# A change to a kernel

A Trainium2 kernel in raw Bass for eight cores. Each change is traced through the code before it is run; then its result is given, and at the end why.

## The inputs

From the reference program:

~~~python
D_MODEL = 2048
BATCH = 1
SEQ = 512
DEPTH = 1
CHUNK = 64
MEM_LEN = 256
D_MIX = D_MODEL
D_A = D_MIX // 2
D_B = D_MIX - D_A
A_HEADS = 8
A_HEAD_DIM = D_A // A_HEADS
SGU_BLOCK = 128
POOL_WINDOWS = (2, 4, 8, 16)
B_GROUPS = len(POOL_WINDOWS)
B_GROUP_DIM = D_B // B_GROUPS
D_IN = 2 * D_A + D_B
XATTN_HEADS = 4
XATTN_HEAD_DIM = D_MODEL // XATTN_HEADS
PEER_HEADS = 8
PEER_N_KEYS = 128
PEER_N_EXPERTS = PEER_N_KEYS * PEER_N_KEYS
PEER_TOPK = 16
PEER_D_KEY = 256
PEER_HALF = PEER_D_KEY // 2
PEER_TOKEN_BLOCK = 128
EPS = 1e-6
kernel_name = "hybrid_sgu_pool_peer_block"
_drawn_inputs = setup_inputs
def setup_inputs(seed: int = 0) -> dict:
    key = jax.random.key(seed)
    ks = jax.random.split(key, 24)
    f32 = jnp.float32
    D = D_MODEL
    def nrm(k, shape, scale):
        return jax.random.normal(k, shape, f32) * scale
    def gain(k, shape):
        return 1.0 + 0.05 * jax.random.normal(k, shape, f32)
    return {
        "x": nrm(ks[0], (BATCH, SEQ, D), 1.0),
        "mem": nrm(ks[1], (BATCH, MEM_LEN, D), 1.0),
        "g_mix": gain(ks[2], (DEPTH, D)),
        "w_in": nrm(ks[3], (DEPTH, D, D_IN), D ** -0.5),
        "sgu_ln_g": gain(ks[4], (DEPTH, D_A)),
        "sgu_ln_b": nrm(ks[5], (DEPTH, D_A), 0.02),
        "sgu_w": nrm(ks[6], (DEPTH, A_HEADS, SGU_BLOCK, SGU_BLOCK), 0.5 * SGU_BLOCK ** -0.5),
        "sgu_b": gain(ks[7], (DEPTH, A_HEADS, SGU_BLOCK)),
        "pool_w": nrm(ks[8], (DEPTH, B_GROUPS, B_GROUP_DIM, B_GROUP_DIM), B_GROUP_DIM ** -0.5),
        "pool_scale": 0.5 + 0.05 * jax.random.normal(ks[9], (DEPTH, D_B), f32),
        "w_out": nrm(ks[10], (DEPTH, D_MIX, D), D_MIX ** -0.5),
        "g_xattn": gain(ks[11], (DEPTH, D)),
        "g_mem": gain(ks[12], (DEPTH, D)),
        "xattn_w_q": nrm(ks[13], (DEPTH, D, D), D ** -0.5),
        "xattn_w_kv": nrm(ks[14], (DEPTH, D, 2 * D), D ** -0.5),
        "xattn_w_o": nrm(ks[15], (DEPTH, D, D), D ** -0.5),
        "g_peer": gain(ks[16], (DEPTH, D)),
        "peer_w_query": nrm(ks[17], (DEPTH, D, PEER_HEADS * PEER_D_KEY), D ** -0.5),
        "peer_sub_keys": nrm(ks[18], (DEPTH, PEER_HEADS, 2, PEER_N_KEYS, PEER_HALF), PEER_HALF ** -0.5),
        "peer_u": nrm(ks[19], (DEPTH, PEER_N_EXPERTS, D), D ** -0.5),
        "peer_v": nrm(ks[20], (DEPTH, PEER_N_EXPERTS, D), 0.7),
        "g_final": gain(ks[21], (D,)),
    }
def setup_inputs(seed=0):
    import zlib
    import numpy as np
    out = dict(_drawn_inputs(seed))
    spreads = {}
    factors = {'sgu_ln_b': 2.915, 'g_xattn': 2.706}
    for name, (base, spread) in spreads.items():
        noise = np.random.default_rng([zlib.crc32(name.encode()), seed]).standard_normal(out[name].shape)
        drawn = base * np.exp(spread * noise) if base else spread * noise
        out[name] = __import__('jax').numpy.asarray(drawn.astype(out[name].dtype))
    for name, factor in factors.items():
        out[name] = (out[name] * factor).astype(out[name].dtype)
    return out
~~~

## The kernel

This version passes the check below. Parts that the changes do not touch are left out, as marked.

~~~python
from contextlib import ExitStack
import concourse.bass as bass
from concourse import mybir
F32 = mybir.dt.float32
U32 = mybir.dt.uint32
ALU = mybir.AluOpType
ACT = mybir.ActivationFunctionType
AX = mybir.AxisListType.X
P = 128
D = 2048
KT = D // P
CORES = 8
SEQ = 512
TOK = SEQ // CORES
WIN = 2 * TOK
M = 256
MT = M // P
DA = 1024
NA = DA // P
XH = 4
HT = KT // XH
PH = 8
PAIRS = PH // 2
NK = 128
TOPK = 16
NE = NK * NK
TILES = PAIRS * TOPK
EPS = 1e-6
SCALE = float(D // XH) ** -0.5
LOWEST = -3.4e38
ONE = 16384
FOUR = 4
SETS = TILES // FOUR
HALF = TILES // 2
GROUP, SHIFT = 8, 64
LATE = ONE + HALF * P
COLS = 512
BLOCK = 4
STAGES = (("v", 2, 4), ("pool", 2, 4), ("u", 2, 4), ("out", 4, 4), ("q", 4, 4), ("key", 16, 1),
          ("val", 4, 4), ("o", 4, 4), ("query", 4, 4))
FIRST, GROUPS, UNIT = {}, [], []
# ... lines 42 to 47 left out
N_UNITS = len(UNIT)
ENDS = {last: e for e, (_, _, last) in enumerate(GROUPS)}
FOLD0 = 4
RAW = 15
ZSLOTS = 3
GRAW = 7
SLOTS = ZSLOTS + GRAW + 1
TAIL = 4
C_GMIX, C_GX, C_GMEM, C_GPEER, C_PSC, C_LNG, C_LNB, C_IOTA = 0, 16, 32, 48, 64, 72, 80, 88
C_ID = 104
C_FOLD = C_ID + P
C_DUP = C_FOLD + TOK
C_ONE = C_DUP + P
N_CONST = C_ONE + P
R_WIN, R_OWN, R_N2, R_N3, R_LN, R_FIN = range(6)
def hybrid_block(nc, wts, x_win, mem_f, const, sgu_w, sgu_b, band, pool_w, keys, g_fin, peer_u, peer_v, out):
    KB = 1024
    base = [(nc.sbuf_base + 127) // 128 * 128]
    def region(nbytes):
        at_ = base[0]
        base[0] += (nbytes + 31) // 32 * 32
        return at_
    def at(name, shape, dt, offset):
        return nc.alloc_sbuf_tensor_at(name, shape, dt, offset=offset)
# ... lines 72 to 103 left out
    oa = at("oa", [P, TILES, P], F32, r_raw + GRAW * 8 * KB)
# ... lines 105 to 124 left out
    ob_c2 = at("ob_c2", [P, TOPK, P], F32, r_op)
# ... lines 126 to 128 left out
    ob = at("ob", [P, 2, FOUR, P], F32, r_ysb)
# ... lines 130 to 140 left out
    iota = at("iota", [P, P], F32, region(4 * P))
    pcol = at("pcol", [P, 2], F32, region(32))
    r_use = [r_a + 12 * KB]
    def by_use(name, dt=F32, sets=()):
        r_use[0] += 4 * TILES * (2 if sets else 1)
        assert r_use[0] <= r_a + 16 * KB
        return at(name, [P, *sets, TILES], dt, r_use[0] - 4 * TILES * (2 if sets else 1))
    own, both, other, below, twin, kept = [by_use(name) for name in ("own", "both", "other", "below", "twin", "kept")]
    token, expert, dropped, gone, second = [by_use(name) for name in ("token", "expert", "dropped", "gone", "second")]
    token_u, v_idx = by_use("token_u", U32), by_use("v_idx", U32)
    ab = by_use("ab", F32, (2,))
# ... lines 152 to 165 left out
    best = at("best", [P, PAIRS, TOPK], F32, region(256))
    idx = at("idx", [P, PAIRS, TOPK], U32, region(256))
    gate = at("gate", [P, PAIRS, TOPK], F32, region(256))
    gsum = at("gsum", [P, 3, PAIRS], F32, region(64))
    dots = at("dots", [P, PAIRS, TOPK], F32, region(256))
    coef = at("coef", [P, PAIRS, TOPK], F32, region(256))
# ... lines 172 to 178 left out
    def gains(c, n, shape):
        a = cst[:, c:c + n].rearrange("p (k a) -> p k a", a=1)
        return a.to_broadcast(shape)
    ctx = ExitStack()
    with ctx:
        ps_g = [ctx.enter_context(nc.psum_tensor(f"ps_g{n}", [P, 512], F32)) for n in range(2)]
        ps_t = [ctx.enter_context(nc.psum_tensor(f"ps_t{n}", [P, 512], F32)) for n in range(2)]
        ps_x = [ctx.enter_context(nc.psum_tensor(f"ps_x{n}", [P, 512], F32)) for n in range(3)]
        ps_s = ctx.enter_context(nc.psum_tensor("ps_s", [P, 512], F32))
        second_ps = [ps_x[2], ps_s]
        def sem(name):
            return ctx.enter_context(nc.semaphore(name))
# ... lines 191 to 194 left out
        cst_in, mix_in, memf_in, key_in, gfin_in, gfin_ps, gfin_ok = (
            sem("cst_in"), sem("mix_in"), sem("memf_in"), sem("key_in"), sem("gfin_in"), sem("gfin_ps"), sem("gfin_ok"))
        x_in = sem("x_in")
        xg_ok, xsq_ok, h_init = sem("xg_ok"), sem("xsq_ok"), sem("h_init")
        st_ps, ms_ok, rt_ok, r_ok = sem("st_ps"), sem("ms_ok"), sem("rt_ok"), sem("r_ok")
        v_norm, sgu_ps, sgu_y, band_ps, ypool_ok, pool_ps = (
            sem("v_norm"), sem("sgu_ps"), sem("sgu_y"), sem("band_ps"), sem("ypool_ok"), sem("pool_ps"))
        u_ok, mix_ok = sem("u_ok"), sem("mix_ok")
        h_ok, hg_ok, sq_ok, sq_ps = sem("h_ok"), sem("hg_ok"), sem("sq_ok"), sem("sq_ps")
        q_ok, val_ok = sem("q_ok"), sem("val_ok")
        memt_ps, memt_ok, msq_ok, spread_ok, mem_ps, row_ok = (
            sem("memt_ps"), sem("memt_ok"), sem("msq_ok"), sem("spread_ok"), sem("mem_ps"), sem("row_ok"))
        tk_ok = sem("tk_ok")
        sc_ps, mx_ok, ex_ok, pn_ok, pT_ps, pT_ok = (
            sem("sc_ps"), sem("mx_ok"), sem("ex_ok"), sem("pn_ok"), sem("pT_ps"), sem("pT_ok"))
        z_ps, z_ok = sem("z_ps"), sem("z_ok")
        qy_ok, qs_ps, qs_ok = sem("qy_ok"), sem("qs_ps"), sem("qs_ok")
        tm_ps, tm_ok = sem("tm_ps"), sem("tm_ok")
        top_ok, best_ok, idx_ok = sem("top_ok"), sem("best_ok"), sem("idx_ok")
        rows_in = [sem(f"rows_in{n}") for n in range(SLOTS)]
        dot_ok, gate_ok, gelu_ok, add_ok, fc_ok = (
            sem("dot_ok"), sem("gate_ok"), sem("gelu_ok"), sem("add_ok"), sem("fc_ok"))
        iota_ok, nab_ok, dist_ok, oa_ok1, ob_ok, at_ps, oat_ok, ob_used = (
            sem("iota_ok"), sem("nab_ok"), sem("dist_ok"), sem("oa_ok1"), sem("ob_ok"), sem("at_ps"), sem("oat_ok"), sem("ob_used"))
        drops_ok, drops_ps = sem("drops_ok"), sem("drops_ps")
        sums_ok, use_ok, late_ok = sem("sums_ok"), sem("use_ok"), sem("late_ok")
        tab_ok, lk_ps, lk_ok, vix_ok, gone_ok = sem("tab_ok"), sem("lk_ps"), sem("lk_ok"), sem("vix_ok"), sem("gone_ok")
        ob1_ok, cb_ok, cb_used, cd_ok, cd_used, c2_ps, c2_ok = (
            sem("ob1_ok"), sem("cb_ok"), sem("cb_used"), sem("cd_ok"), sem("cd_used"), sem("c2_ps"), sem("c2_ok"))
        fin_ps, fsq_ok, fss_ps, fg_ok, od_ok, oa_ok, o_st, o_st1 = (
            sem("fin_ps"), sem("fsq_ok"), sem("fss_ps"), sem("fg_ok"), sem("od_ok"), sem("oa_ok"), sem("o_st"), sem("o_st1"))
        chain = sem("chain")
        block = ctx.enter_context(nc.Block())
        L_MEM = FIRST["q"] + 3
        L_KEY = [FIRST["key"] + 8 * p + 7 for p in range(2)]
        L_O = FIRST["query"] - 1
        L_QY = [FIRST["query"] + 4 * i + 3 for i in range(PAIRS)]
        def folded(i):
            name, g, _ = GROUPS[FOLD0 + i]
            return {"u": (u_ok, g + 1), "out": (h_ok, g + 1), "q": (q_ok, g + 1), "key": (tk_ok, g + 1),
                    "val": (val_ok, g + 1), "o": (h_ok, 4 + g + 1), "query": (qy_ok, g + 1)}[name]
        @block.sync
        def _(sp):
            def load_unit(u):
                if u >= RAW:
                    sp.wait_ge(unit_done, u - RAW + 1)
                sp.dma_start(w_raw[:, u % RAW].rearrange("p k n -> p (k n)"), wts[u]).then_inc(w_landed[u % RAW], 16)
# ... lines 242 to 263 left out
        def _(pool):
            def gather(n):
# ... lines 266 to 269 left out
                else:
                    pool.wait_ge(vix_ok, j // HALF + 1)
                if n < ZSLOTS:
                    pool.wait_ge(unit_done, FIRST["o"])
# ... lines 274 to 277 left out
                if n >= SLOTS:
                    done = n - SLOTS
                    if done < TILES:
                        pool.wait_ge(dot_ok, done + 1)
                    else:
                        pool.wait_ge(add_ok, done - TILES + 1)
                if n < TILES:
                    pool.indirect_dma_start(slot[n % SLOTS], None, peer_u,
# ... lines 286 to 299 left out
        def _(act):
            def root(n, t):
                act.wait_ge(ms_ok, n)
                act.activation(t, t, ACT.Sqrt).then_inc(rt_ok, 1)
            def evacuate(e):
# ... lines 305 to 308 left out
                if name == "v":
                    act.wait_ge(r_ok, 1)
                    act.activation(v_tm[:, cols], src, ACT.Gelu, scale=rst[:, R_WIN:R_WIN + 1]).then_inc(y_ok, 1)
                    return
                if name == "pool":
# ... lines 314 to 322 left out
                act.activation(ysb[:, e % 2], src, ACT.Copy,
                               scale=1.0 if r is None else rst[:, r:r + 1]).then_inc(y_ok, 1)
            def operand(e):
                name, g, _ = GROUPS[e]
                four = slice(BLOCK * g, BLOCK * g + BLOCK)
                act.wait_ge(t_ok, e - FOLD0 + 1)
                src = ps_t[e % 2][:, 0:BLOCK * TOK].rearrange("p (k t) -> p k t", t=TOK)
                if name == "q":
                    act.activation(op[0][:, four], src, ACT.Copy).then_inc(q_ok, 1)
                else:
                    act.activation(op[1][:, four], src, ACT.Copy).then_inc(val_ok, 1)
            def queries(i, e):
                act.wait_ge(t_ok, e - FOLD0 + 1)
                if i:
                    act.wait_ge(qs_ps, i)
                act.activation(qy[:, :, :, :], ps_t[e % 2][:, 0:BLOCK * TOK].rearrange("p (a s t) -> p s a t", a=2, s=2),
                               ACT.Copy).then_inc(qy_ok, 1)
            def query_scores(i):
                act.wait_ge(qs_ps, i + 1)
                if i == 0:
                    act.wait_ge(r_ok, 5)
                else:
                    act.wait_ge(top_ok, i)
                for a in range(2):
                    half = slice(a * TOK, (a + 1) * TOK)
                    act.activation(s_w[half].rearrange("p s n -> p (s n)"), ps_x[a][half, 0:2 * NK], ACT.Copy,
                                   scale=rst[half, R_N3:R_N3 + 1]).then_inc(qs_ok, 1)
            def gelu_u(g):
                act.wait_ge(t_ok, g + 1)
                act.activation(u_fm[:, BLOCK * g:BLOCK * g + BLOCK],
                               ps_t[g % 2][:, 0:BLOCK * TOK].rearrange("p (k t) -> p k t", t=TOK),
                               ACT.Gelu).then_inc(u_ok, 1)
            def memory_squares(m):
                act.wait_ge(memt_ok, 4 * m + 4)
                if m:
                    act.wait_ge(msq_ok, m)
                act.activation(mem_sq[:, :], memt[:, m], ACT.Square, accum_out=mst[:, m:m + 1]).then_inc(msq_ok, 1)
            def exps(p):
                act.wait_ge(mx_ok, p + 1)
                act.activation(prob[:, p], prob[:, p], ACT.Exp, bias=soft[:, 0, p:p + 1], scale=SCALE,
                               accum_out=soft[:, 1, p:p + 1]).then_inc(ex_ok, 1)
            def prob_copy(p):
                act.wait_ge(pT_ps, p + 1)
                act.activation(probT[:, p], ps_x[1][:, 0:M].rearrange("p (m c) -> p m c", m=MT), ACT.Copy).then_inc(pT_ok, 1)
            def token_major(c):
                act.wait_ge(tm_ps, c + 1)
                cols = slice(c * COLS, c * COLS + COLS)
                act.wait_ge(r_ok, 5)
                act.activation(n3[:, cols], ps_x[2][:, :], ACT.Copy, scale=rst[:, R_N3:R_N3 + 1]).then_inc(tm_ok, 1)
            act.wait_ge(cst_in, 16)
            for u in range(N_UNITS + TAIL):
# ... lines 374 to 400 left out
                        exps(p)
                    if u == L_KEY[p] + 3:
                        prob_copy(p)
                if u == L_O + 2:
                    root(5, rst[:, R_N3:R_N3 + 1])
                if 0 <= u - (L_O + 3) < 4:
                    token_major(u - (L_O + 3))
                if u - 2 in ENDS and GROUPS[ENDS[u - 2]][0] == "query":
                    query_scores(GROUPS[ENDS[u - 2]][1])
            def gelu_gate(i):
                act.wait_ge(best_ok, i + 1)
                act.activation(gate[:, i], best[:, i], ACT.Exp, bias=gsum[:, 0, i:i + 1],
                               accum_out=gsum[:, 1, i:i + 1]).then_inc(gate_ok, 1)
                act.wait_ge(dot_ok, TOPK * (i + 1))
                act.activation(coef[:, i], dots[:, i], ACT.Gelu).then_inc(gelu_ok, 1)
            def turned(s):
                act.wait_ge(at_ps, s + 1)
                act.activation(oat[:, FOUR * s:FOUR * s + FOUR], ps_t[s % 2][:, :].rearrange("p (n s) -> p n s", n=FOUR),
                               ACT.Copy).then_inc(oat_ok, 1)
            def one_hots(s):
                uses = range(FOUR * s, FOUR * s + FOUR)
                act.wait_ge(nab_ok, s // (SETS // PAIRS) + 1)
                if s:
                    act.wait_ge(oa_ok1, FOUR * s)
                    act.wait_ge(ob_ok, FOUR * s)
                for n in uses:
                    for a in range(2):
                        act.activation(dist[:, a, n % FOUR], iota[:, :], ACT.Abs, bias=nab[:, a, n:n + 1]).then_inc(dist_ok, 1)
                act.wait_ge(dist_ok, 2 * FOUR * (s + 1))
                for n in uses:
                    act.activation(oa[:, n], dist[:, 0, n % FOUR], ACT.Relu, bias=1.0, scale=-1.0).then_inc(oa_ok1, 1)
                if s >= 2:
                    act.wait_ge(ob_used, FOUR * (s - 1))
                for n in uses:
                    act.activation(ob[:, s % 2, n % FOUR], dist[:, 1, n % FOUR], ACT.Relu, bias=own[:, n:n + 1],
                                   scale=below[:, n:n + 1]).then_inc(ob_ok, 1)
            def gone_sums(s):
                i, uses = s // (SETS // PAIRS), range(FOUR * s, FOUR * s + FOUR)
                if s:
                    act.wait_ge(ob1_ok, FOUR * s)
                    act.wait_ge(cb_ok, FOUR * s)
                else:
                    act.wait_ge(oa_ok1, TILES)
                    act.wait_ge(ob_ok, TILES)
                for n in uses:
                    act.activation(dist[:, 0, n % FOUR], iota[:, :], ACT.Abs, bias=nab[:, 1, n:n + 1]).then_inc(dist_ok, 1)
                act.wait_ge(dist_ok, 2 * TILES + FOUR * (s + 1))
                for n in uses:
                    act.activation(dist[:, 1, n % FOUR], dist[:, 0, n % FOUR], ACT.Relu, bias=1.0, scale=-1.0).then_inc(ob1_ok, 1)
                act.wait_ge(ob1_ok, FOUR * (s + 1))
                act.wait_ge(gone_ok, i + 1)
                if s >= 2:
                    act.wait_ge(cb_used, FOUR * (s - 1))
                for n in uses:
                    act.activation(ob[:, s % 2, n % FOUR], dist[:, 1, n % FOUR], ACT.Copy, scale=gone[:, n:n + 1]).then_inc(cb_ok, 1)
            act.wait_ge(iota_ok, 1)
            for b in range(2):
                act.wait_ge(gfin_ps, b + 1)
                act.activation(gfin[:, b], ps_t[b][:, :], ACT.Copy).then_inc(gfin_ok, 1)
            for s in range(SETS):
                one_hots(s)
                if s:
                    turned(s - 1)
                if s == 11:
                    gelu_gate(0)
            turned(SETS - 1)
            act.wait_ge(ob_used, TILES)
            act.activation(tab[:, 0], ps_s[:, 0:P], ACT.Copy).then_inc(sums_ok, 1)
            act.activation(tab_late[:, :], ps_s[:, P:2 * P], ACT.Copy).then_inc(sums_ok, 1)
            gelu_gate(1)
            for s in range(SETS // 2):
                gone_sums(s)
            act.wait_ge(cb_used, HALF)
            act.activation(tab[:, 1], ps_t[0][:, 0:P], ACT.Copy).then_inc(tab_ok, 1)
            gelu_gate(2)
            gelu_gate(3)
            act.activation(fsum[:, 6:7], cst[:, C_ONE:C_ONE + 1], ACT.Sqrt)
            for b in range(2):
                act.wait_ge(fin_ps, b + 1)
                act.activation(out_sq[:, b], ps_g[b][:, :], ACT.Square, accum_out=fsum[:, b:b + 1]).then_inc(fsq_ok, 1)
            act.wait_ge(ms_ok, 6)
            act.activation(rst[:, R_FIN:R_FIN + 1], rst[:, R_FIN:R_FIN + 1], ACT.Sqrt).then_inc(rt_ok, 1)
            act.wait_ge(r_ok, 6)
            act.wait_ge(fg_ok, 2)
            act.activation(res[:, 1], res[:, 1], ACT.Copy, scale=rst[:, R_FIN:R_FIN + 1]).then_inc(oa_ok, 1)
# ... lines 486 to 489 left out
        def _(dve):
            links = [0]
            def link(ins):
                links[0] += 1
                ins.then_inc(chain, 1)
                dve.wait_ge(chain, links[0])
            def mean(t, src, width):
                return dve.tensor_scalar(t, src, 1.0 / width, EPS, ALU.mult, ALU.add).then_inc(ms_ok, 1)
            def inverse(n, t):
                dve.wait_ge(rt_ok, n)
                dve.reciprocal(t, t).then_inc(r_ok, 1)
# ... lines 501 to 523 left out
            def keyed(e):
                _, n, _ = GROUPS[e]
                head, g = n // 4, n % 4
                if head == 2:
                    dve.wait_ge(sc_ps, g + 1)
                dve.wait_ge(t_ok, e - FOLD0 + 1)
                dve.tensor_tensor(t_fm[:, BLOCK * g:BLOCK * g + BLOCK, head % 2],
                                  ps_t[e % 2][:, 0:BLOCK * TOK].rearrange("p (k t) -> p k t", t=TOK),
                                  gains(C_GMEM + BLOCK * g, BLOCK, [P, BLOCK, TOK]), ALU.mult).then_inc(tk_ok, 1)
            def layernorm_stats():
                dve.wait_ge(y_ok, 2)
                dve.bn_stats(ln_st[:, 0:6], v_tm[:, 0:512])
                link(dve.bn_stats(ln_st[:, 6:12], v_tm[:, 512:1024]))
                link(dve.bn_aggr(ln_st[:, 12:14], ln_st[:, 0:12]))
                dve.tensor_scalar(ln_st[:, 13:14], ln_st[:, 13:14], EPS, None, ALU.add).then_inc(ms_ok, 1)
            def layernorm():
                dve.wait_ge(rt_ok, 2)
                link(dve.reciprocal(rst[:, R_LN:R_LN + 1], ln_st[:, 13:14]))
                dve.tensor_scalar(v_tm[:, :], v_tm[:, :], ln_st[:, 12:13], rst[:, R_LN:R_LN + 1],
                                  ALU.subtract, ALU.mult).then_inc(v_norm, 1)
            def gated():
                gained = [P, NA, TOK]
                dve.wait_ge(mix_in, 64)
                dve.wait_ge(sgu_ps, 1)
                link(dve.tensor_tensor(yb[:, :, :], ps_x[2][:, :].rearrange("p (k t) -> p k t", t=TOK),
                                       gains(C_LNB, NA, gained), ALU.mult))
                link(dve.tensor_tensor(yb[:, :, :], yb[:, :, :], sgub[:, :, :], ALU.add))
                dve.wait_ge(sgu_ps, 2)
                link(dve.tensor_tensor(mixed[:, :, :], ps_x[0][:, :].rearrange("p (k t) -> p k t", t=TOK),
                                       gains(C_LNG, NA, gained), ALU.mult))
                dve.tensor_tensor(mixed[:, :, :], mixed[:, :, :], yb[:, :, :], ALU.add).then_inc(sgu_y, 1)
            def maxima(p):
                dve.wait_ge(sc_ps, 4 * p + 4)
                dve.wait_ge(row_ok, 1)
                link(dve.tensor_tensor(prob[:, p], ps_s[:, M:2 * M], r_row[:, :], ALU.mult))
                link(dve.tensor_reduce(soft[:, 0, p:p + 1], prob[:, p], AX, ALU.max))
                dve.tensor_scalar(soft[:, 0, p:p + 1], soft[:, 0, p:p + 1], -SCALE, None, ALU.mult).then_inc(mx_ok, 1)
            def normalised(p):
                dve.wait_ge(ex_ok, p + 1)
                link(dve.reciprocal(soft[:, 2, p:p + 1], soft[:, 1, p:p + 1]))
                dve.scalar_tensor_tensor(prob[:, p], prob[:, p], soft[:, 2, p:p + 1], r_row[:, :],
                                         ALU.mult, ALU.mult).then_inc(pn_ok, 1)
            def attended(p, c):
                dve.wait_ge(z_ps, 4 * p + c + 1)
                dve.tensor_tensor(z[:, 4 * c:4 * c + 4, 2 * p:2 * p + 2],
                                  ps_x[(2 + c) % 3][:, :].rearrange("p (k a t) -> p k a t", k=4, a=2),
                                  cst[:, C_GMEM + 4 * c:C_GMEM + 4 * c + 4].rearrange("p (k a t) -> p k a t", a=1, t=1)
                                  .to_broadcast([P, 4, 2, TOK]), ALU.mult).then_inc(z_ok, 1)
# ... lines 572 to 586 left out
            def best_keys(i):
                dve.wait_ge(qs_ok, 2 * i + 2)
                top16([top_v[:, s] for s in range(2)], [top_i[:, s] for s in range(2)],
                      [s_w[:, s] for s in range(2)], [s_rest[:, s] for s in range(2)])
                dve.sem_inc(top_ok, 1)
            def best_pairs(i):
                dve.tensor_copy(top_f[:, :, :], top_i[:, :, :])
                link(dve.tensor_tensor(cand[:, :, :],
                                       top_v[:, 0].rearrange("p (a b) -> p a b", b=1).to_broadcast([P, TOPK, TOPK]),
                                       top_v[:, 1].rearrange("p (a b) -> p a b", a=1).to_broadcast([P, TOPK, TOPK]), ALU.add))
                flat = cand[:, :, :].rearrange("p a b -> p (a b)")
                top16([best[:, i]], [pos[:, :]], [flat], [cand_rest[:, :]])
                dve.tensor_scalar(gsum[:, 0, i:i + 1], best[:, i, 0:1], -1.0, None, ALU.mult).then_inc(best_ok, 1)
            def expert_numbers(i):
                dve.tensor_scalar(pos_ab[:, 0], pos[:, :], 4, None, ALU.logical_shift_right)
                link(dve.tensor_scalar(pos_ab[:, 1], pos[:, :], 15, None, ALU.bitwise_and))
                link(dve.tensor_copy(pos_f[:, :, :], pos_ab[:, :, :]))
                for s in range(2):
                    last = dve.tensor_tensor(match[:, s], pos_f[:, s].rearrange("p (n a) -> p n a", a=1).to_broadcast([P, TOPK, TOPK]),
                                             cst[:, C_IOTA:C_IOTA + TOPK].rearrange("p (a n) -> p a n", a=1).to_broadcast([P, TOPK, TOPK]),
                                             ALU.is_equal)
                link(last)
                for s in range(2):
# ... lines 610 to 612 left out
                pair = slice(TOPK * i, TOPK * (i + 1))
                link(dve.tensor_reduce(ab[:, :, pair], match[:, :, :, :], AX, ALU.add))
                dve.scalar_tensor_tensor(idx[:, i], ab[:, 0, pair], float(NK), ab[:, 1, pair], ALU.mult, ALU.add).then_inc(idx_ok, 1)
                dve.tensor_scalar(nab[:, :, pair], ab[:, :, pair], -1.0, None, ALU.mult).then_inc(nab_ok, 1)
            def numbers():
                for j in range(P // TOPK):
                    last = dve.tensor_scalar(iota[:, TOPK * j:TOPK * (j + 1)], cst[:, C_IOTA:C_IOTA + TOPK], float(TOPK * j), None, ALU.add)
                link(last)
                link(dve.scalar_tensor_tensor(dist[:, 0, 0], ident, 1.0, iota[:, :], ALU.mult, ALU.mult, accum_out=pcol[:, 0:1]))
                link(dve.tensor_scalar(pcol[:, 1:2], pcol[:, 0:1], float(ONE), None, ALU.add))
                link(dve.tensor_scalar(own[:, :], iota[:, 0:TILES], float(P), pcol[:, 1:2], ALU.mult, ALU.add))
                dve.tensor_scalar(below[:, :], own[:, :], -1.0, None, ALU.mult).then_inc(iota_ok, 1)
                link(dve.tensor_scalar(grp[:, :], cst[:, C_IOTA:C_IOTA + TOPK], -float(GROUP), pcol[:, 0:1], ALU.mult, ALU.add))
                link(dve.tensor_scalar(drops[:, 0:TOPK], grp[:, :], -0.5, None, ALU.is_gt))
                link(dve.scalar_tensor_tensor(grp[:, :], grp[:, :], GROUP - 0.5, drops[:, 0:TOPK], ALU.is_lt, ALU.mult))
            def use_tables():
                dve.wait_ge(sums_ok, 2)
                early, late = tab[:, 0], tab_late[:, :]
                one_early, one_late = tab[:, 1], tab2[:, :]
                dve.scalar_tensor_tensor(one_early, early, float(2 * ONE) - 0.5, early, ALU.is_lt, ALU.mult)
                link(dve.scalar_tensor_tensor(one_late, late, float(2 * ONE) - 0.5, late, ALU.is_lt, ALU.mult))
                link(dve.scalar_tensor_tensor(cross[:, :], one_early, 0.5, one_late, ALU.is_gt, ALU.mult))
                dve.tensor_tensor(tab[:, 0], early, cross[:, :], ALU.add)
                link(dve.scalar_tensor_tensor(one_early, one_late, 0.5, one_early, ALU.is_gt, ALU.mult))
                link(dve.tensor_tensor(tab_late[:, :], late, one_early, ALU.add))
                dve.sem_inc(use_ok, 1)
            def late_table():
                dve.wait_ge(tab_ok, 1)
                dve.wait_ge(cd_used, HALF)
                link(dve.scalar_tensor_tensor(cross[:, :], cross[:, :], 0.5, tab[:, 1], ALU.is_gt, ALU.mult))
                dve.tensor_tensor(tab2[:, :], ps_t[1][:, 0:P], cross[:, :], ALU.add).then_inc(late_ok, 1)
            def lookup(n):
                at_key = ps_x[n // FOUR % 2][:, n % FOUR * P:n % FOUR * P + P]
                dve.wait_ge(lk_ps, n // FOUR + 1)
                dve.scalar_tensor_tensor(at_key, iota[:, :], ab[:, 1, n:n + 1], at_key, ALU.is_equal, ALU.mult,
                                         accum_out=both[:, n:n + 1]).then_inc(lk_ok, 1)
            def twins(a):
                dve.wait_ge(lk_ok, HALF * (a + 1))
                u = slice(HALF * a, HALF * (a + 1))
                dve.scalar_tensor_tensor(expert[:, u], ab[:, 0, u], float(NK), ab[:, 1, u], ALU.mult, ALU.add)
                link(dve.tensor_tensor(other[:, u], both[:, u], own[:, u], ALU.subtract))
                dve.tensor_copy(token_u[:, u], other[:, u])
                dve.tensor_tensor(dropped[:, u], other[:, u], own[:, u], ALU.is_gt)
                link(dve.tensor_scalar(paired[:, u], other[:, u], float(ONE) - 0.5, None, ALU.is_ge))
                link(dve.scalar_tensor_tensor(paired[:, u], other[:, u], float(2 * ONE) - 0.5, paired[:, u], ALU.is_lt, ALU.mult))
                link(dve.tensor_tensor(dropped[:, u], dropped[:, u], paired[:, u], ALU.mult))
                link(dve.tensor_reduce(drop_n[:, 0:1], dropped[:, 0:HALF * (a + 1)], AX, ALU.add))
                dve.tensor_scalar(drops[:, :], ones, drop_n[:, 0:1], None, ALU.mult).then_inc(drops_ok, 1)
                dve.tensor_scalar(group_u[:, :], token_u[:, u], P - 1, 3, ALU.bitwise_and, ALU.logical_shift_right)
                link(dve.tensor_scalar(token_u[:, u], token_u[:, u], TOK - 1, None, ALU.bitwise_and))
                dve.tensor_copy(token[:, u], token_u[:, u])
                link(dve.tensor_copy(group[:, :], group_u[:, :]))
                link(dve.tensor_tensor(at_group[:, :, :], group[:, :].rearrange("p (n g) -> p n g", g=1).to_broadcast([P, HALF, TOPK]),
                                       cst[:, C_IOTA:C_IOTA + TOPK].rearrange("p (n g) -> p n g", n=1).to_broadcast([P, HALF, TOPK]),
                                       ALU.is_equal))
            def roles(a):
                u = slice(HALF * a, HALF * (a + 1))
                dve.wait_ge(drops_ps, a + 1)
                by_group = ps_t[1][:, P:P + TOPK]
                dve.scalar_tensor_tensor(drops[:, 0:TOPK], grp[:, :], 1.0, by_group, ALU.mult, ALU.mult, accum_out=drop_n[:, 1:2])
                link(dve.tensor_tensor(at_group[:, :, :], at_group[:, :, :],
                                       by_group.rearrange("p (n g) -> p n g", n=1).to_broadcast([P, HALF, TOPK]), ALU.mult))
                link(dve.tensor_reduce(ahead[:, :], at_group[:, :, :], AX, ALU.add))
                link(dve.tensor_scalar(ahead[:, :], ahead[:, :], drop_n[:, 1:2], float(SHIFT), ALU.subtract, ALU.mult))
                link(dve.scalar_tensor_tensor(ahead[:, :], other[:, u], LATE - 0.5, ahead[:, :], ALU.is_ge if a else ALU.is_lt, ALU.mult))
                link(dve.tensor_tensor(ahead[:, :], ahead[:, :], other[:, u], ALU.add))
                link(dve.tensor_tensor(ahead[:, :], ahead[:, :], own[:, u], ALU.subtract))
                dve.scalar_tensor_tensor(dropped[:, u], ahead[:, :], 0.5, paired[:, u], ALU.is_gt, ALU.mult)
                link(dve.scalar_tensor_tensor(kept[:, u], ahead[:, :], -0.5, paired[:, u], ALU.is_lt, ALU.mult))
                dve.scalar_tensor_tensor(v_idx[:, u], dropped[:, u], float(NE), expert[:, u], ALU.mult, ALU.add).then_inc(vix_ok, 1)
                link(dve.scalar_tensor_tensor(twin[:, u], token[:, u], 1.0, kept[:, u], ALU.add, ALU.mult))
            dve.wait_ge(cst_in, 16)
            dve.wait_ge(x_in, 16)
            for u in range(N_UNITS + TAIL):
# ... lines 687 to 693 left out
                if u == 4:
                    dve.wait_ge(st_ps, 2)
                    dve.tensor_copy(rst[:, R_OWN:R_OWN + 1], ps_s[:, 1:2]).then_inc(r_ok, 1)
                if u == 8:
                    layernorm_stats()
# ... lines 699 to 745 left out
                for i in range(2):
                    if u == L_QY[i] + 2:
                        best_keys(i)
                        best_pairs(i)
                        expert_numbers(i)
            def coefficients(i):
                dve.wait_ge(gate_ok, i + 1)
                link(dve.reciprocal(gsum[:, 2, i:i + 1], gsum[:, 1, i:i + 1]))
                dve.wait_ge(gelu_ok, i + 1)
                link(dve.scalar_tensor_tensor(coef[:, i], coef[:, i], gsum[:, 2, i:i + 1], gate[:, i], ALU.mult, ALU.mult))
            def split(i):
                u = slice(TOPK * i, TOPK * (i + 1))
                dve.tensor_tensor(gone[:, u], coef[:, i], dropped[:, u], ALU.mult).then_inc(gone_ok, 1)
                dve.wait_ge(gone_ok, i + 1)
                link(dve.tensor_tensor(coef[:, i], coef[:, i], gone[:, u], ALU.subtract))
                link(dve.tensor_tensor(foldc[:, i], fold_m.rearrange("p (k t) -> p k t", k=1).to_broadcast([P, TOPK, TOK]),
                                       coef[:, i].rearrange("p (k t) -> p k t", t=1).to_broadcast([P, TOPK, TOK]),
                                       ALU.mult))
            def gone_sum(n):
                if n >= HALF + TOPK:
                    dve.wait_ge(cd_used, n - HALF - TOPK + 1)
                dve.tensor_scalar(ob_c2[:, n % TOPK], iota[:, :], ab[:, 1, n:n + 1], gone[:, n:n + 1],
                                  ALU.is_equal, ALU.mult).then_inc(cd_ok, 1)
            def seconds(s):
                dve.wait_ge(c2_ps, s + 1)
                uses = range(FOUR * s, FOUR * s + FOUR)
                for n in uses:
                    at_key = second_ps[s % 2][:, n % FOUR * P:n % FOUR * P + P]
                    ins = dve.scalar_tensor_tensor(at_key, iota[:, :], ab[:, 1, n:n + 1], at_key, ALU.is_equal, ALU.mult,
                                                   accum_out=second[:, n:n + 1])
                ins.then_inc(c2_ok, 1)
                dve.wait_ge(c2_ok, s + 1)
                for n in uses:
                    ins = dve.tensor_scalar(more[:, s % 2, n % FOUR], iota[:, 1:TOK + 1], twin[:, n:n + 1], second[:, n:n + 1],
                                            ALU.is_equal, ALU.mult)
                link(ins)
                i, k = FOUR * s // TOPK, FOUR * s % TOPK
                dve.tensor_tensor(foldc[:, i, k:k + FOUR], foldc[:, i, k:k + FOUR], more[:, s % 2], ALU.add).then_inc(fc_ok, 1)
            dve.wait_ge(tm_ok, 4)
            for n in range(TILES):
                i, k = n // TOPK, n % TOPK
                dve.wait_ge(rows_in[n % SLOTS], 16 * (n // SLOTS + 1))
                rows = slot[n % SLOTS]
                dve.scalar_tensor_tensor(rows, rows, 1.0, n3[:, :], ALU.mult, ALU.mult,
                                         accum_out=dots[:, i, k:k + 1]).then_inc(dot_ok, 1)
                if i in (1, 2) and k == 12:
                    coefficients(i - 1)
                if n == 32:
                    use_tables()
                if 32 <= n < 43:
                    for m in range(3 * (n - 32), min(HALF, 3 * (n - 32) + 3)):
                        lookup(m)
                if n == 43:
                    twins(0)
                if n == 44:
                    roles(0)
                    split(0)
                if n == 45:
                    split(1)
                if n in (58, 60, 62):
                    seconds((n - 58) // 2)
                if n in (3, 4, 5):
                    (best_keys, best_pairs, expert_numbers)[n - 3](2)
                if n in (9, 10, 11):
                    (best_keys, best_pairs, expert_numbers)[n - 9](3)
            seconds(3)
            for n in range(HALF, HALF + TOPK):
                lookup(n)
            seconds(4)
            for n in range(HALF + TOPK, TILES):
                lookup(n)
            twins(1)
            seconds(5)
            roles(1)
            for i in (2, 3):
                coefficients(i)
                split(i)
            seconds(6)
            for n in range(HALF, HALF + TOPK):
                gone_sum(n)
            seconds(7)
# ... lines 827 to 842 left out
        def _(pe):
# ... lines 844 to 883 left out
            def fold(e):
                i = e - FOLD0
                pe.wait_ge(y_ok, e + 1)
                if i >= 2:
                    pe.wait_ge(*folded(i - 2))
                for c in range(BLOCK):
                    ins = pe.matmul(ps_t[e % 2][:, c * TOK:(c + 1) * TOK], ysb[:, e % 2, c * P:(c + 1) * P], fold_m,
                                    start=True, stop=True)
                ins.then_inc(t_ok, 1)
            def square_sums(e):
                name, g, _ = GROUPS[e]
                n = g if name == "out" else 4 + g
                col = 2 if name == "out" else 3
                pe.wait_ge(sq_ok, n + 1)
                for k in range(BLOCK):
                    ins = pe.matmul(ps_s[:, col:col + 1], sq[:, n % 2, k].rearrange("p a t -> p (a t)"), ones[:, 0:1],
                                    start=g == 0 and k == 0, stop=g == 3 and k == BLOCK - 1)
                ins.then_inc(sq_ps, 1)
            def memory_transpose(c):
                if c == 0:
                    pe.wait_ge(memf_in, 16)
                    pe.wait_ge(mix_ok, 1)
                if c >= 3:
                    pe.wait_ge(memt_ok, c - 2)
                m = c // 4
                for n in range(4):
                    ins = pe.transpose(ps_x[c % 3][:, n * P:(n + 1) * P], memf[:, c % 4 * 4 + n, m * P:(m + 1) * P], ident)
                ins.then_inc(memt_ps, 1)
            def scores(p, c):
                pe.wait_ge(tk_ok, 8 * p + 4 + c + 1)
                for k in range(4 * c, 4 * c + 4):
                    ins = pe.matmul(ps_s[:, M:2 * M], t_fm[:, k].rearrange("p a t -> p (a t)"), memf[:, k],
                                    start=k == 0, stop=k == KT - 1)
                ins.then_inc(sc_ps, 1)
            def prob_transpose(p):
                pe.wait_ge(pn_ok, p + 1)
                for m in range(MT):
                    ins = pe.transpose(ps_x[1][:, m * P:(m + 1) * P], prob[:, p, m * P:(m + 1) * P], ident)
                ins.then_inc(pT_ps, 1)
            def attend(p, c):
                pe.wait_ge(pT_ok, p + 1)
                if c == 0 and p == 0:
                    pe.wait_ge(memt_ok, 8)
                if c == 3:
                    pe.wait_ge(z_ok, 4 * p + 1)
                for n in range(4):
                    k = 4 * c + n
                    for m in range(MT):
                        ins = pe.matmul(ps_x[(2 + c) % 3][:, n * P:(n + 1) * P], memt[:, m, k * P:(k + 1) * P], probT[:, p, m],
                                        start=m == 0, stop=m == MT - 1)
                ins.then_inc(z_ps, 1)
            def token_major(c):
                if c:
                    pe.wait_ge(tm_ok, c)
                for n in range(4):
                    k = 4 * c + n
                    ins = pe.transpose(ps_x[2][:, n * P:(n + 1) * P], hgd[:, k].rearrange("p a t -> p (a t)"), ident)
                ins.then_inc(tm_ps, 1)
            def key_scores(i):
                pe.wait_ge(qy_ok, i + 1)
                if i:
                    pe.wait_ge(qs_ok, 2 * i)
                else:
                    pe.wait_ge(key_in, 16)
                for a in range(2):
                    for s in range(2):
                        ins = pe.matmul(ps_x[a][:, s * NK:(s + 1) * NK], qy[:, s].rearrange("p a t -> p (a t)"),
                                        keyf[:, 2 * (2 * i + a) + s], start=True, stop=True)
                ins.then_inc(qs_ps, 1)
            pe.wait_ge(cst_in, 16)
            for u in range(N_UNITS + TAIL):
# ... lines 955 to 961 left out
                if u == 4:
                    pe.wait_ge(r_ok, 1)
                    pe.matmul(ps_s[:, 1:2], dup_m, rst[:, R_WIN:R_WIN + 1], start=True, stop=True).then_inc(st_ps, 1)
                if u - 1 in ENDS and ENDS[u - 1] >= FOLD0:
                    fold(ENDS[u - 1])
# ... lines 967 to 1014 left out
            for b in range(2):
                for s in range(2):
                    c = 2 * s + b
                    ins = pe.matmul(ps_t[b][s * TOK:(s + 1) * TOK, :], ones[0:1, 0:TOK], g_row[0:1, c * COLS:(c + 1) * COLS],
                                    start=True, stop=True)
                ins.then_inc(gfin_ps, 1)
            pe.wait_ge(y_ok, len(GROUPS))
            for k in range(KT):
# ... lines 1023 to 1025 left out
            for s in range(SETS):
                uses = range(FOUR * s, FOUR * s + FOUR)
                if s < 2:
                    pe.wait_ge(gfin_ok, 2)
                else:
                    pe.wait_ge(oat_ok, s - 1)
                for n in uses:
                    pe.wait_ge(oa_ok1, n + 1)
                    ins = pe.transpose(ps_t[s % 2][:, n % FOUR * P:n % FOUR * P + P], oa[:, n], ident)
                ins.then_inc(at_ps, 1)
                for n in uses:
                    pe.wait_ge(ob_ok, n + 1)
                    late = n // HALF * P
                    pe.matmul(ps_s[:, late:late + P], oa[:, n], ob[:, s % 2, n % FOUR], start=n % HALF == 0,
                              stop=n % HALF == HALF - 1).then_inc(ob_used, 1)
            def lookups(s):
                if s >= 2:
                    pe.wait_ge(lk_ok, FOUR * (s - 1))
                table = tab[:, 0] if s < SETS // 2 else tab_late[:, :]
                for n in range(FOUR * s, FOUR * s + FOUR):
                    ins = pe.matmul(ps_x[s % 2][:, n % FOUR * P:n % FOUR * P + P], oat[:, n], table, start=True, stop=True)
                ins.then_inc(lk_ps, 1)
            def gone_table(i):
                for n in range(TOPK * i, TOPK * (i + 1)):
                    if n < HALF:
                        pe.wait_ge(cb_ok, n + 1)
                        b, used = ob[:, n // FOUR % 2, n % FOUR], cb_used
                    else:
                        pe.wait_ge(cd_ok, n - HALF + 1)
                        b, used = ob_c2[:, n % TOPK], cd_used
                    pe.matmul(ps_t[n // HALF][:, 0:P], oa[:, n], b, start=n % HALF == 0, stop=n % HALF == HALF - 1).then_inc(used, 1)
            def second_lookups(s):
                if s >= 2:
                    pe.wait_ge(c2_ok, s - 1)
                if s == SETS // 2:
                    pe.wait_ge(late_ok, 1)
                table = tab[:, 1] if s < SETS // 2 else tab2[:, :]
                for n in range(FOUR * s, FOUR * s + FOUR):
                    at_key = second_ps[s % 2][:, n % FOUR * P:n % FOUR * P + P]
                    ins = pe.matmul(at_key, oat[:, n], table, start=True, stop=True)
                ins.then_inc(c2_ps, 1)
            pe.wait_ge(oat_ok, SETS)
            pe.wait_ge(use_ok, 1)
            def drop_sums():
                pe.matmul(ps_t[1][:, P:P + TOPK], drops[:, :], grp[:, :], start=True, stop=True).then_inc(drops_ps, 1)
# ... lines 1071 to 1114 left out
def kernel(x, mem, g_mix, w_in, sgu_ln_g, sgu_ln_b, sgu_w, sgu_b, pool_w, pool_scale, w_out,
# ... lines 1116 to 1120 left out
    def arr(a):
        return np.asarray(a)
    def units(w):
        k, n = w.shape[0] // (BLOCK * P), w.shape[1] // COLS
        return w.reshape(k, BLOCK, P, n, COLS).transpose(3, 0, 2, 1, 4).reshape(n * k, P, BLOCK * COLS)
    def cols(v):
        return v.reshape(-1, P).T
# ... lines 1128 to 1147 left out
        np.broadcast_to(np.arange(TOPK, dtype=np.float32), (P, TOPK)), eye, twice, dup, np.ones((P, P), np.float32)], axis=1)
# ... lines 1149 to 1160 left out
    tokens, gating, bias = arr(x)[0], arr(sgu_w)[0], arr(sgu_b)[0]
    maps = []
    for core in range(CORES):
        own = core * TOK
# ... lines 1165 to 1167 left out
        gate = np.zeros((WIN, NA, TOK), np.float32)
# ... lines 1169 to 1185 left out
    ins = [nc.dram_tensor(name, maps[0][name].shape, F32, kind="ExternalInput").ap() for name in order]
    out = nc.dram_tensor("out", (TOK, D), F32, kind="ExternalOutput").ap()
# ... lines 1188 to 1191 left out
~~~

## The check

Each version is built for the chip and then run in the instruction-level simulator with its race detector on. The run must end, and the outputs must be finite and agree with the reference within bounds. A version can fail by a data race, a semaphore race, a deadlock, NaN or inf, wrong values, a read of memory that it has not written, or a refusal by the build. The simulator fills memory that was never written with NaN and refuses most reads of bytes that still belong to an earlier tile. The race detector takes semaphore waits and drains, with what follows from them, as order. Queue order serves between TensorE's matmuls and transposes, except in the row-tile case below; on another engine it does not order a compute instruction's write after an earlier compute instruction's read, whatever the distance. It also counts as data races, when nothing orders them, two engines on one PSUM bank and 32-partition quadrant, reads included; two matmuls from different row tiles of one tiling mode into one bank and quadrant; and two Pool instructions in which different Q7 cores both read or both write the same 16 partitions, the cores being counted from each operand's start partition. A wait on an engine's compute instruction covers its earlier compute instructions. Most reads of SBUF or PSUM bytes last written under another tensor's name are refused, padding included.

## Change 1, to the kernel above

~~~diff
--- before.py
+++ after.py
@@ -216,6 +216,7 @@
             sem("dot_ok"), sem("gate_ok"), sem("gelu_ok"), sem("add_ok"), sem("fc_ok"))
         iota_ok, nab_ok, dist_ok, oa_ok1, ob_ok, at_ps, oat_ok, ob_used = (
             sem("iota_ok"), sem("nab_ok"), sem("dist_ok"), sem("oa_ok1"), sem("ob_ok"), sem("at_ps"), sem("oat_ok"), sem("ob_used"))
+        obd_ok = sem("obd_ok")
         drops_ok, drops_ps = sem("drops_ok"), sem("drops_ps")
         sums_ok, use_ok, late_ok = sem("sums_ok"), sem("use_ok"), sem("late_ok")
         tab_ok, lk_ps, lk_ok, vix_ok, gone_ok = sem("tab_ok"), sem("lk_ps"), sem("lk_ok"), sem("vix_ok"), sem("gone_ok")
@@ -407,12 +408,14 @@
                     token_major(u - (L_O + 3))
                 if u - 2 in ENDS and GROUPS[ENDS[u - 2]][0] == "query":
                     query_scores(GROUPS[ENDS[u - 2]][1])
-            def gelu_gate(i):
-                act.wait_ge(best_ok, i + 1)
-                act.activation(gate[:, i], best[:, i], ACT.Exp, bias=gsum[:, 0, i:i + 1],
-                               accum_out=gsum[:, 1, i:i + 1]).then_inc(gate_ok, 1)
-                act.wait_ge(dot_ok, TOPK * (i + 1))
-                act.activation(coef[:, i], dots[:, i], ACT.Gelu).then_inc(gelu_ok, 1)
+            def gelu_gates(a):
+                for i in (2 * a, 2 * a + 1):
+                    act.wait_ge(best_ok, i + 1)
+                    act.activation(gate[:, i], best[:, i], ACT.Exp, bias=gsum[:, 0, i:i + 1],
+                                   accum_out=gsum[:, 1, i:i + 1]).then_inc(gate_ok, 1)
+                for i in (2 * a, 2 * a + 1):
+                    act.wait_ge(dot_ok, TOPK * (i + 1))
+                    act.activation(coef[:, i], dots[:, i], ACT.Gelu).then_inc(gelu_ok, 1)
             def turned(s):
                 act.wait_ge(at_ps, s + 1)
                 act.activation(oat[:, FOUR * s:FOUR * s + FOUR], ps_t[s % 2][:, :].rearrange("p (n s) -> p n s", n=FOUR),
@@ -420,15 +423,19 @@
             def one_hots(s):
                 uses = range(FOUR * s, FOUR * s + FOUR)
                 act.wait_ge(nab_ok, s // (SETS // PAIRS) + 1)
+                early = s < SETS // 2
                 if s:
                     act.wait_ge(oa_ok1, FOUR * s)
-                    act.wait_ge(ob_ok, FOUR * s)
+                    if early:
+                        act.wait_ge(ob_ok, FOUR * s)
                 for n in uses:
-                    for a in range(2):
+                    for a in range(2 if early else 1):
                         act.activation(dist[:, a, n % FOUR], iota[:, :], ACT.Abs, bias=nab[:, a, n:n + 1]).then_inc(dist_ok, 1)
-                act.wait_ge(dist_ok, 2 * FOUR * (s + 1))
+                act.wait_ge(dist_ok, FOUR * (s + 1 + min(s + 1, SETS // 2)))
                 for n in uses:
                     act.activation(oa[:, n], dist[:, 0, n % FOUR], ACT.Relu, bias=1.0, scale=-1.0).then_inc(oa_ok1, 1)
+                if not early:
+                    return
                 if s >= 2:
                     act.wait_ge(ob_used, FOUR * (s - 1))
                 for n in uses:
@@ -441,10 +448,10 @@
                     act.wait_ge(cb_ok, FOUR * s)
                 else:
                     act.wait_ge(oa_ok1, TILES)
-                    act.wait_ge(ob_ok, TILES)
+                    act.wait_ge(ob_ok, HALF)
                 for n in uses:
                     act.activation(dist[:, 0, n % FOUR], iota[:, :], ACT.Abs, bias=nab[:, 1, n:n + 1]).then_inc(dist_ok, 1)
-                act.wait_ge(dist_ok, 2 * TILES + FOUR * (s + 1))
+                act.wait_ge(dist_ok, TILES + HALF + FOUR * (s + 1))
                 for n in uses:
                     act.activation(dist[:, 1, n % FOUR], dist[:, 0, n % FOUR], ACT.Relu, bias=1.0, scale=-1.0).then_inc(ob1_ok, 1)
                 act.wait_ge(ob1_ok, FOUR * (s + 1))
@@ -461,19 +468,16 @@
                 one_hots(s)
                 if s:
                     turned(s - 1)
-                if s == 11:
-                    gelu_gate(0)
             turned(SETS - 1)
             act.wait_ge(ob_used, TILES)
             act.activation(tab[:, 0], ps_s[:, 0:P], ACT.Copy).then_inc(sums_ok, 1)
             act.activation(tab_late[:, :], ps_s[:, P:2 * P], ACT.Copy).then_inc(sums_ok, 1)
-            gelu_gate(1)
+            gelu_gates(0)
             for s in range(SETS // 2):
                 gone_sums(s)
             act.wait_ge(cb_used, HALF)
             act.activation(tab[:, 1], ps_t[0][:, 0:P], ACT.Copy).then_inc(tab_ok, 1)
-            gelu_gate(2)
-            gelu_gate(3)
+            gelu_gates(1)
             act.activation(fsum[:, 6:7], cst[:, C_ONE:C_ONE + 1], ACT.Sqrt)
             for b in range(2):
                 act.wait_ge(fin_ps, b + 1)
@@ -625,6 +629,13 @@
                 link(dve.tensor_scalar(grp[:, :], cst[:, C_IOTA:C_IOTA + TOPK], -float(GROUP), pcol[:, 0:1], ALU.mult, ALU.add))
                 link(dve.tensor_scalar(drops[:, 0:TOPK], grp[:, :], -0.5, None, ALU.is_gt))
                 link(dve.scalar_tensor_tensor(grp[:, :], grp[:, :], GROUP - 0.5, drops[:, 0:TOPK], ALU.is_lt, ALU.mult))
+            def second_key(n):
+                if n == HALF:
+                    dve.wait_ge(gfin_ps, 2)
+                if n >= HALF + TOPK:
+                    dve.wait_ge(ob_used, n - TOPK + 1)
+                dve.tensor_scalar(ob_c2[:, n % TOPK], iota[:, :], ab[:, 1, n:n + 1], own[:, n:n + 1],
+                                  ALU.is_equal, ALU.mult).then_inc(obd_ok, 1)
             def use_tables():
                 dve.wait_ge(sums_ok, 2)
                 early, late = tab[:, 0], tab_late[:, :]
@@ -788,19 +799,22 @@
                 rows = slot[n % SLOTS]
                 dve.scalar_tensor_tensor(rows, rows, 1.0, n3[:, :], ALU.mult, ALU.mult,
                                          accum_out=dots[:, i, k:k + 1]).then_inc(dot_ok, 1)
-                if i in (1, 2) and k == 12:
-                    coefficients(i - 1)
-                if n == 32:
+                if 12 <= n < 28:
+                    second_key(HALF + 2 * (n - 12))
+                    second_key(HALF + 2 * (n - 12) + 1)
+                if n == 30:
                     use_tables()
-                if 32 <= n < 43:
-                    for m in range(3 * (n - 32), min(HALF, 3 * (n - 32) + 3)):
+                if 30 <= n < 41:
+                    for m in range(3 * (n - 30), min(HALF, 3 * (n - 30) + 3)):
                         lookup(m)
+                if n == 41:
+                    twins(0)
+                if n == 42:
+                    roles(0)
+                    coefficients(0)
+                    split(0)
                 if n == 43:
-                    twins(0)
-                if n == 44:
-                    roles(0)
-                    split(0)
-                if n == 45:
+                    coefficients(1)
                     split(1)
                 if n in (58, 60, 62):
                     seconds((n - 58) // 2)
@@ -1034,9 +1048,14 @@
                     ins = pe.transpose(ps_t[s % 2][:, n % FOUR * P:n % FOUR * P + P], oa[:, n], ident)
                 ins.then_inc(at_ps, 1)
                 for n in uses:
-                    pe.wait_ge(ob_ok, n + 1)
+                    if n < HALF:
+                        pe.wait_ge(ob_ok, n + 1)
+                        b = ob[:, s % 2, n % FOUR]
+                    else:
+                        pe.wait_ge(obd_ok, n - HALF + 1)
+                        b = ob_c2[:, n % TOPK]
                     late = n // HALF * P
-                    pe.matmul(ps_s[:, late:late + P], oa[:, n], ob[:, s % 2, n % FOUR], start=n % HALF == 0,
+                    pe.matmul(ps_s[:, late:late + P], oa[:, n], b, start=n % HALF == 0,
                               stop=n % HALF == HALF - 1).then_inc(ob_used, 1)
             def lookups(s):
                 if s >= 2:
~~~

### Trace

1. Hunks in diff order.
 - Semaphore `obd_ok` is added.
 - `gelu_gate(i)` becomes `gelu_gates(a)`: two Exp, then two Gelu (`gate`, `gsum`, `coef`).
 - `one_hots(s)`: for s >= 8 only `dist[:, 0]` and `oa` are written, and the `dist_ok` target changes.
 - `gone_sums`: targets become `ob_ok` HALF and `dist_ok` TILES + HALF + ...
 - ACT main order: `gelu_gate(0)` leaves s == 11; the pairs go to after the sums and after `tab_ok`.
 - New DVE `second_key(n)` writes `ob_c2[:, n % 16]` and increments `obd_ok`.
 - DVE loop: second keys at n = 12..27, tables at 30, lookups 30..40, `twins` 41, `roles`/`coefficients`/`split` 42, 43.
 - PE: for n >= 32 the moving operand is `ob_c2`, behind `obd_ok`.

2. Constants: TILES = 64, SETS = 16, HALF = 32, TOPK = 16, FOUR = 4. `second_key(HALF + 2 * (n - 12))` gives 32, 33 at n = 12; 48, 49 at n = 20; 62, 63 at n = 27. That makes 32 calls, so `obd_ok` ends at 32. PE waits `n - HALF + 1`, which is 1 for use 32 and 32 for use 63. Use and increment correspond one to one, in order.

3. Are the inputs of `second_key` written? Uses 32..47 need `ab` of pair 2 and 48..63 that of pair 3. `expert_numbers(2)` runs at n = 5 and `(3)` at n = 11, each with `link(dve.tensor_reduce(ab[:, :, pair], ...))`, a semaphore wait before n = 12. `iota` and `own` come from `numbers()` under `link`. Its call is in unprinted lines, but ACT needs `iota_ok` before its one-hot loop and DVE needs `sums_ok` from after that loop, so the call must precede the blocking part of the DVE loop. The inputs are there.

4. Operand rules: `tensor_scalar` has one SBUF tensor, two F32 `[P, 1]` pointer scalars and an SBUF output. The Trainium skill's vector page asks that two such scalars share a dtype, and they do. All start at partition 0. The form is that of `gone_sum`. Value: `own` where `iota` equals the second key, otherwise 0. The old Relu gave `own - own*|iota - key|` clipped at 0, so the same integers.

5. Which earlier readers of the bytes at `r_op` remain when `second_key(32)` writes? The shown users of operand data are PE matmuls over `op`. The write waits `gfin_ps` 2, incremented by PE after its whole unit loop; a wait on an engine's compute instruction covers its earlier compute instructions. ACT's writes into `op` precede the PE reads through `q_ok` and `val_ok`. The lines that list other tensors at `r_op` are left out, as are the KT matmuls after `pe.wait_ge(y_ok, len(GROUPS))`. No printed line puts a live tensor there, so an alias remains a residual uncertainty and not a finding.

6. Can the `gfin_ps` wait block? By n = 9 `best_keys(3)` has waited `qs_ok` 8, so ACT has finished `query_scores(3)` and PE `key_scores(3)`. `tm_ok` 4 was waited before the loop. PE then reaches the gfin matmuls without any printed need of later DVE work. It closes.

7. Slot reuse: `second_key(48)` overwrites slot 0, last read by PE use 32. It waits `ob_used` 33, which is exactly use 32's completion. `second_key(63)` waits 48, which is use 47. The same wait orders the earlier DVE write too.

8. Could DVE at n = 20 and PE wait on each other? Use 32 needs set 8: `oat_ok` 7, `oa_ok1` 36 for the four transposes, `obd_ok` 1 from n = 12. ACT runs `one_hots(8)` once `nab_ok` is 3 (n = 5) and `one_hots(12)` once it is 4 (n = 11). Set 15 waits `oat_ok` 14; `turned(13)` comes after `one_hots(14)`. None of this waits on dots, since the `s == 11` gate is gone. At n = 27 `second_key(63)` needs `ob_used` 48, thus `obd_ok` 16, given at n = 19. No cycle.

9. `dist` counts: s = 0 gives 4*(1+1) = 8; s = 7 gives 64; s = 8 gives 4*(9+8) = 68 = 64 + 4; s = 15 gives 96. `gone_sums(0)` waits 96 + 4 = 100. At s = 8 the rewrite of `dist[:, 0]` waits `oa_ok1` 32, covering the set 7 reads. `dist[:, 1]` is next written in `gone_sums(0)`, behind `ob_ok` 32, which covers its last readers. The dropped `ob_ok` wait for late sets guarded only `dist[:, 1]`, unwritten there.

10. `ob` slots: early sets still wait `ob_used` 4*(s-1). `gone_sums` writes `ob` after ACT's `act.wait_ge(ob_used, TILES)`, so PE reads are over.

11. Later `gone_sum(32..47)` writes `ob_c2` with no wait of its own. Are PE's reads of uses 48..63 ordered before it? ACT waits `ob_used` 64, then increments `sums_ok`; `use_tables` waits `sums_ok` 2 at n = 30, long before. The order follows transitively.

12. The moved gates: at n = 30 DVE waits `sums_ok`, which ACT gives before `gelu_gates(0)`. ACT then needs `dot_ok` 32 (dot 31); between, DVE runs `use_tables` and lookups, which need only PE (`oat_ok` 16, `use_ok`). At n = 42 `coefficients(0)` waits `gate_ok` 1 and `gelu_ok` 1, both reachable. Exp 0, 1 then Gelu 0, 1 keep count i+1 covering pair i. `gone_sums(0)` needs `gone_ok` 1 from n = 42, and sets 4..7 need 2 from n = 43.

13. Second gates: `gelu_gates(1)` needs dots 48 and 64 after `tab_ok`; `seconds(0)` at n = 58 needs `tab_ok` only indirectly, which comes earlier on ACT. `coefficients(2)`, `(3)` remain in the tail, so each pair runs once.

14. Lookups: n = 30 takes 0..2, n = 40 takes 30, 31: 32 in all before `twins(0)` waits `lk_ok` 32. `roles(0)` links `kept` and `twin` after `dropped`, so `split(0)` reads settled bytes; `coefficients(0)` ends in a link before `split(0)` reads `coef`. PE's call order past `drop_sums` is left out, but the order of DVE's events for it (tables, lookups, twins, roles, split) is unchanged.

15. PSUM: `second_key` touches none. Sums into `ps_s` keep their PE order and start flags. ACT reads that bank after `ob_used` 64, and DVE's `ps_x` lookups wait `lk_ps`.

16. Weighed: the riskiest new access is the early write of `ob_c2` over `r_op`, closed by `dve.wait_ge(gfin_ps, 2)` as far as printed lines show; the reuse is closed by `dve.wait_ge(ob_used, n - TOPK + 1)`. The expected outcome is a pass, with hidden aliasing as the remaining doubt.

Verdict before the run: it passes the check (chance of passing: 85 in 100).

### Result

The version passed the check. It also gave the right result on a Trainium2 chip.

## Why change 1 passed

A near version failed with a data race:

~~~text
RaceCondition: Single-core race (core 0)
READ(coef_146) without proper synchronization with prior op WRITE(coef_146) which is Activation instruction #296, but this READ is only synchronized with Activation instructions through #294.
Prior Instruction I-1551 : ACT Activation wait:S[dot_ok]>=32 out=[dt.float32@coef_146_set+16:[[64, 128], [1, 16]]] in=[dt.float32@dots_145_set+16:[[64, 128], [1, 16]], 0, 1, 0] func=ActivationFunctionType.Gelu  update:S[gelu_ok]++1
[cut]
~~~

From that version to this one (the hunks that bear on the fault; 2 others are left out):

~~~diff
--- before.py
+++ after.py
@@ -801,6 +800,4 @@
                 dve.scalar_tensor_tensor(rows, rows, 1.0, n3[:, :], ALU.mult, ALU.mult,
                                          accum_out=dots[:, i, k:k + 1]).then_inc(dot_ok, 1)
-                if i in (1, 2) and k == 12:
-                    coefficients(i - 1)
                 if 12 <= n < 28:
                     second_key(HALF + 2 * (n - 12))
@@ -815,6 +812,8 @@
                 if n == 42:
                     roles(0)
+                    coefficients(0)
                     split(0)
                 if n == 43:
+                    coefficients(1)
                     split(1)
                 if n in (58, 60, 62):
~~~

The easiest place to break is `split(1)` in the DVE loop. It reads `coef[:, 1]` in `dve.tensor_tensor(gone[:, u], coef[:, i], dropped[:, u], ALU.mult)` and has no wait of its own on ACT. The line that keeps it right is `coefficients(1)` just ahead of it under `if n == 43:`. That function holds `dve.wait_ge(gelu_ok, i + 1)` and ends in a `link`.

In the near version `coefficients(i - 1)` ran under `if i in (1, 2) and k == 12:`. For pair 1 this is n = 44, while `split(1)` stood at n = 43. The split therefore came one dot before the wait on the Gelu. The message fits: ACT #296 is the pair-1 Gelu, with `dot_ok` >= 32 and coef+16. The unnamed READ is likely the first line of `split(1)`. The read was ordered only through #294, likely the second `sums_ok` copy that `use_tables` waits for, with the pair-1 Exp between; this holds if ACT's gates there still stood as before the change, since those hunks are not printed.

The kernel before the change was protected because `split(1)` stood at n = 45. The rule is the check's: a read on another engine needs a wait that covers the write. The Trainium skill agrees that engines synchronise only through semaphores.

The trace in hindsight. Steps 12 and 14 decided it: moved gates and `coefficients(0)` before `split(0)`. Step 14 did not write out pair 1, the pair the near version broke; step 12 covered only the counts of its gate. Step 5 overstates one point: no printed PE matmul reads `op`, and the printed lines show only ACT writing it. No other false step was found. Recounted: 32 calls of `second_key`, `dist_ok` targets 8, 64, 68, 96 and 100, `obd_ok` 16 at n = 19, and `ob_used` 33 and 48 all hold. Step 3 rests on the unprinted call of `numbers()`, step 5 on the unprinted tensors at `r_op`, steps 13 and 14 on the unprinted PE order. The pass settles the aliasing doubt of step 5 for the checker, and the right result on the chip agrees.

To carry over. When a consumer without its own cross-engine wait is moved earlier in an unrolled loop, work out the trip at which each pair's waiting producer step runs and check that it still comes first for every pair, not only the first.
